# A change to a kernel

A Trainium2 kernel in Tile. Each change is traced through the code before it is run; then its result is given, and at the end why.

## The inputs

From the reference program:

~~~python
D_MODEL = 1024
BATCH = 1
SEQ = 512
DEPTH = 2
GRID_W = 64
CTX_LEN = 256
EPS = 1e-6
N_MIXERS = 3
POOL_SLOT, ATTN_SLOT, SGU_SLOT = 0, 1, 2
N_POOL_LAYERS = len(range(POOL_SLOT, DEPTH, N_MIXERS))
N_ATTN_LAYERS = len(range(ATTN_SLOT, DEPTH, N_MIXERS))
N_SGU_LAYERS = len(range(SGU_SLOT, DEPTH, N_MIXERS))
CTX_LAST_READER = max([i for i in range(DEPTH) if i % N_MIXERS == ATTN_SLOT], default=-1)
POOL_WINDOWS = (2, 4, 8, 16)
POOL_GROUPS = len(POOL_WINDOWS)
POOL_CH = D_MODEL // POOL_GROUPS
HEAD_DIM = 64
N_Q_HEADS = D_MODEL // HEAD_DIM
N_KV_HEADS = 4
Q_PER_KV = N_Q_HEADS // N_KV_HEADS
Q_DIM = N_Q_HEADS * HEAD_DIM
KV_DIM = N_KV_HEADS * HEAD_DIM
QKV_DIM = Q_DIM + 2 * KV_DIM
ROPE_THETA = 10000.0
ROPE_AXIS_DIM = HEAD_DIM // 2
Q_BLOCK = 128
CHUNK = 128
SGU_WIDTH = D_MODEL
SGU_CH = 128
SGU_GROUPS = SGU_WIDTH // SGU_CH
N_EXPERT_GROUPS = 4
EXPERTS_PER_GROUP = 4
N_EXPERTS = N_EXPERT_GROUPS * EXPERTS_PER_GROUP
TOPK_IN_GROUP = 2
D_EXPERT = 256
def setup_inputs(seed=0):
    out = dict(first_inputs(seed))
    for name, value in second_inputs(seed + 1).items():
        if name != "x":
            out[name + "_2"] = value
    return out
def setup_inputs(seed=0):
    import zlib
    import numpy as np
    out = dict(_drawn_inputs(seed))
    spreads = {}
    factors = {'norm1_g': 4.539,
     'pool_ls': 3.415,
     'attn_qg': 8.0,
     'attn_kg': 8.0,
     'moe_brg': 20.754,
     'moe_bre': 37.401,
     'norm2_g': 6.733,
     'pool_b': 3.188,
     'ffn_conv_b_2': 20.933,
     'norm_gains_2': 4.614}
    for name, (base, spread) in spreads.items():
        noise = np.random.default_rng([zlib.crc32(name.encode()), seed]).standard_normal(out[name].shape)
        drawn = base * np.exp(spread * noise) if base else spread * noise
        out[name] = __import__('jax').numpy.asarray(drawn.astype(out[name].dtype))
    for name, factor in factors.items():
        out[name] = (out[name] * factor).astype(out[name].dtype)
    return out
~~~

## The kernel

This version passes the check below. Parts that the changes do not touch are left out, as marked.

~~~python
import math
import numpy as np
import concourse.bass as bass
import concourse.mybir as mybir
from concourse.masks import make_identity
F32 = mybir.dt.float32
F32R = mybir.dt.float32r
F16 = mybir.dt.float16
BF16 = mybir.dt.bfloat16
I32 = mybir.dt.int32
AF = mybir.ActivationFunctionType
ALU = mybir.AluOpType
AX = mybir.AxisListType
ds = bass.ds
D = 1024
NCH = 8
T = 512
TC = 256
EPS = 1e-6
NEG = -1e30
NEXP = 16
# ... lines 22 to 36 left out
def build(tc, A, out, stop=None, dbg=None):
    nc = tc.nc
    V, S, G, PE = nc.vector, nc.scalar, nc.gpsimd, nc.tensor
    import contextlib
    es = contextlib.ExitStack()
    const = es.enter_context(tc.tile_pool(name="const", bufs=1))
# ... lines 43 to 46 left out
    t2p = es.enter_context(tc.tile_pool(name="t2", bufs=10))
    s8p = es.enter_context(tc.tile_pool(name="s8", bufs=10))
    smp = es.enter_context(tc.tile_pool(name="sm", bufs=1))
    psp = es.enter_context(tc.tile_pool(name="ps", bufs=8, space=bass.MemoryType.PSUM))
    drp = es.enter_context(tc.tile_pool(name="dr", bufs=1, space=bass.MemoryType.DRAM))
    ph = K()
    class phase:
        def __init__(self, **n):
            self.n = n
# ... lines 56 to 67 left out
    def PS(dt=F32):
        return psp.tile([128, 512], dt, tag="ps", name=nm("ps"))
# ... lines 70 to 78 left out
    def t2(dt=F32, n=512):
        return t2p.tile([128, 516], dt, tag="t2", name=nm("t2"))[:, 0:n]
    def s8r():
        return s8(F32R)
    def tv(shape, dt=F32):
        n = math.prod(shape)
        t = t2p.tile([128, 516 if dt == F32 else 1032], dt, tag="t2", name=nm("tv"))[:, 0:n]
        ax = "abcd"[: len(shape)]
        return t.rearrange(f"p ({' '.join(ax)}) -> p {' '.join(ax)}", **dict(zip(ax, shape)))
    def t2r():
        return t2p.tile([128, 516], F32R, tag="t2", name=nm("t2r"))[:, 0:512]
# ... lines 90 to 95 left out
    mm = PE.matmul
# ... lines 97 to 100 left out
    zero1 = const.tile([128, 1], F32, name="zero1")
    V.memset(zero1, 0.0)
    ones = const.tile([128, 1], F32, name="ones")
    V.memset(ones, 1.0)
    ones128 = const.tile([128, 128], F32, name="ones128")
    V.memset(ones128, 1.0)
    def vc(name, i=0, n=1):
        o = _VEC[name] + i
        return vec[:, o : o + n]
    def dump(name, ap):
        if dbg is not None and name in dbg:
            nc.sync.dma_start(dbg[name], ap)
    x = pers.tile([128, NCH, T], F32, name="x")
    xc = pers.tile([128, NCH, TC], F32, name="xc")
    for h in range(2):
        nc.sync.dma_start(x[:, 4 * h : 4 * h + 4, :], A["xT"][:, 4 * h : 4 * h + 4, :])
    def transpose(dst, src, idt=None):
        PE.transpose(dst, src, ident if idt is None else idt)
    epst = const.tile([128, 1], F32, name="epst")
    V.memset(epst, EPS)
    def rstd_from(ss, scale, shape, tag, o=None):
        wide_ = shape[1] > 32
        def tmp(sfx):
            return t2(n=shape[1]) if wide_ else sm(shape, tag=tag + sfx)
        r = tmp("_r")
        S.activation(r, ss, AF.Sqrt, scale=scale, bias=epst)
        y = tmp("_y")
        V.reciprocal(y, r)
        q = tmp("_q")
        V.scalar_tensor_tensor(q, y, -0.5, y, op0=ALU.mult, op1=ALU.mult)
        V.tensor_scalar(r, ss, scale, EPS, op0=ALU.mult, op1=ALU.add)
        V.tensor_tensor(q, q, r, op=ALU.mult)
        if o is None:
# ... lines 134 to 166 stand in the diff
        lo = lop.tile([128, 1024], F32R, tag="lo", name=nm("lo"))
        S.copy(hi[:, :n], raw)
        eng = G if nsplit[0] % 4 == 3 else V
        nsplit[0] += 1
        eng.tensor_tensor(lo[:, :n], raw, hi[:, :n], op=ALU.subtract)
        return hi, lo
    nraw = [0]
    ring = []
    def load_raw(src, n=2048):
        slots = [rawp] * 3
        if getattr(ph, "rawx", None) is not None:
            slots.append(ph.rawx)
        slots += ring
        pool = slots[nraw[0] % len(slots)]
        nraw[0] += 1
        raw = pool if pool in ring else pool.tile([128, 2048], F32, tag="raw", name=nm("raw"))
        d = nc.sync.dma_start(raw[:, :n], src)
        tc.keep_in_program_order(d)
        return raw
    def mm3(ps, ahi, alo, bhi, blo, start, stop):
        mm(ps, ahi, bhi, start=start, stop=False)
        mm(ps, ahi, blo, start=False, stop=False)
        mm(ps, alo, bhi, start=False, stop=stop)
    cs = const.tile([128, NCH, 32], F32, name="cs")
    V.memset(cs, 0.0)
    S.activation(cs[:, :, 0], vc("c", 0, 8), AF.Silu)
    S.activation(cs[:, :, 1], vc("c_ctx", 0, 8), AF.Silu)
    mod = [pers.tile([128, 48, 2], F32, name=f"mod{l}") for l in range(2)]
    def adaln_block(l, nb):
        adaln_mm(l, nb)
        adaln_end(l, nb)
    adps = {}
    def adaln_mm(l, nb):
        ps = adps[l, nb] = PS()
        for u in range(2):
            raw = load_raw(A["wmod"][l, nb, :, 2048 * u : 2048 * u + 2048])
            for kk in range(4):
                mm(ps[32 * kk : 32 * kk + 32, :], cs[:, 4 * u + kk, :], raw[:, 512 * kk : 512 * kk + 512],
                   start=(u == 0), stop=(u == 1), tile_position=(0, 32 * kk))
    def adaln_end(l, nb):
        ev = t2()
        S.copy(ev, adps.pop((l, nb)))
        pt = PS()
        for b in range(4):
            transpose(pt[:, b * 128 : b * 128 + 128], ev[:, b * 128 : b * 128 + 128])
        m = mod[l][:, 4 * nb : 4 * nb + 4, :]
        V.reduce_sum(m, pt.rearrange("p (b g r) -> p b r g", g=4, r=32)[:, :, 0:2, :], axis=AX.X)
        V.tensor_tensor(m, m, vc("b_mod", 48 * l + 4 * nb, 4).rearrange("p (b o) -> p b o", o=1).to_broadcast([128, 4, 2]),
                        op=ALU.add)
    def gain_mod(l, normname, chunk, r, tag):
        a = sm([128, 8], tag=tag)
        V.scalar_tensor_tensor(a, mod[l][:, 8 * chunk : 8 * chunk + 8, r], 1.0, vc(normname, 8 * l, 8),
                               op0=ALU.add, op1=ALU.mult)
        return a
    def shift(l, chunk, r):
        return mod[l][:, 8 * chunk : 8 * chunk + 8, r]
# ... lines 223 to 225 left out
    rows = [(x, T, 0), (xc, TC, 1)]
    corr = const.tile([128, 4, 16], F32, name="corr")
    S.dma_start(corr, A["corr"])
# ... lines 229 to 237 left out
    def stats(r):
        xr, n, _ = rows[r]
        ss = SumSq(n)
        for c in range(NCH):
            ss.add(xr[:, c, :])
        return ss
    def half_cols(r, h):
        a = sm([128, 4], tag=f"a1_{r}{h}")
        V.scalar_tensor_tensor(a, mod[0][:, 8 + 4 * h : 12 + 4 * h, r], 1.0, vc("norm1_g", 4 * h, 4),
                               op0=ALU.add, op1=ALU.mult)
        return a
    def half_gate(r, h):
        g_ = sm([128, 4], tag=f"gl{r}{h}")
        V.tensor_tensor(g_, mod[0][:, 16 + 4 * h : 20 + 4 * h, r], vc("pool_ls", 4 * h, 4), op=ALU.mult)
        b_ = sm([128, 4], tag=f"glb{r}{h}")
        V.tensor_tensor(b_, g_, vc("pool_b", 4 * h, 4), op=ALU.mult)
        return g_, b_
    rb, a1, gl, pooled = {}, {}, {}, {}
    ssq = [SumSq(T), SumSq(TC)]
    hps = {}
    def pool_pre(r, g):
        xr, n, _ = rows[r]
        hps[r, g] = []
        for k in range(2):
            c = 2 * g + k
            hp = wide()
            V.memset(hp[:, 0:8], 0.0)
            V.memset(hp[:, 8 + n : 16 + n], 0.0)
            tmp = t2()
            V.scalar_tensor_tensor(tmp[:, :n], xr[:, c, :], a1[r, c // 4][:, c % 4 : c % 4 + 1], rb[r][:, :n],
                                   op0=ALU.mult, op1=ALU.mult)
            S.activation(hp[:, 8 : 8 + n], tmp[:, :n], AF.Identity, bias=shift(0, 0, r)[:, c : c + 1])
            hps[r, g].append(hp)
    def pool_win(r, g):
# ... lines 272 to 277 stand in the diff
            lo_, hi_ = 0, n + 16
            for stp in range(g + 1):
# ... lines 280 to 295 stand in the diff
            ps_p.append(p)
        pooled[r, g] = ps_p
    def pool_back(r, g):
        xr, n, _ = rows[r]
        ps_p = pooled.pop((r, g))
        g_, b_ = gl[r, g // 2]
        for f in range(2):
            c = 2 * g + f
            ps = PS()
            for k in range(2):
                mm(ps[:, :n], poolw[:, (2 * g + k) * 256 + f * 128 : (2 * g + k) * 256 + f * 128 + 128],
                   ps_p[k][:, :n], start=(k == 0), stop=(k == 1))
            ev = t2()
            S.activation(ev[:, :n], ps[:, :n], AF.Identity, scale=g_[:, c % 4 : c % 4 + 1], bias=b_[:, c % 4 : c % 4 + 1])
            G.tensor_tensor(xr[:, c, :], xr[:, c, :], ev[:, :n], op=ALU.add)
    def pool_sq(r, g):
        for f in range(2):
            ssq[r].add(rows[r][0][:, 2 * g + f, :])
    rowi = const.tile([128, 128], F32, name="rowi")
    coli = const.tile([128, 1], F32, name="coli")
    rowi_i = t2p.tile([128, 516], I32, tag="t2", name="rowi_i")[:, 0:128]
    coli_i = t2p.tile([128, 516], I32, tag="t2", name="coli_i")[:, 0:1]
    G.iota(rowi_i, pattern=[[1, 128]], base=0, channel_multiplier=0)
    G.iota(coli_i, pattern=[[0, 1]], base=0, channel_multiplier=1)
    V.tensor_copy(rowi, rowi_i)
    V.tensor_copy(coli, coli_i)
    tri = const.tile([128, 128], BF16, name="tri")
    V.tensor_scalar(tri, rowi, coli, None, op0=ALU.is_gt)
    onesb = const.tile([128, 128], BF16, name="onesb")
    V.memset(onesb, 1.0)
    pri = const.tile([128, 4], F32, name="pri")
    V.tensor_scalar(pri, rowi[:, 0:4], -1.0, 4.0, op0=ALU.mult, op1=ALU.add)
# ... lines 328 to 335 left out
    def moe_start(l, segs, cap):
        st = K()
        st.l, st.cap = l, cap
        st.segs, st.ntb = [], 0
# ... lines 340 to 344 left out
        st.h2d = drp.tile([st.ntb * 128, D], F32, name=f"h2d{l}")
        st.ytok = drp.tile([2 * st.ntb * 128 + 128, D], F32, name=f"ytok{l}")
        st.LG = gsm([128, st.ntb, 20], tag="LG")
        st.wr = gsm([128, NCH, 32], tag="wr")
        S.dma_start(st.wr, A["wr"][:, l])
        st.trs = []
# ... lines 351 to 354 left out
    def moe_chunk(st, i, c):
# ... lines 356 to 362 left out
        mm(q.psl[32 * k : 32 * k + 32, : q.n], st.wr[:, c, :], hch(q, c), start=(c < 4), stop=(c >= 4),
           tile_position=(0, 32 * k))
    def moe_shift(st, i):
        q = st.segs[i]
        b2 = shift(st.l, 3, q.r)
        pc = PS()
        for c in range(NCH):
            mm(pc[:, 0:20], b2[:, c : c + 1].to_broadcast([128, 128]), st.wr[:, c, 0:20],
               start=(c == 0), stop=(c == NCH - 1))
        q.cst = gsm([128, 1, 20], tag=f"cst{i}")
        V.tensor_tensor(q.cst[:, 0, :], pc[:, 0:20], rbias[:, st.l, :], op=ALU.add)
        q.b2r = half("b2")
        for h_ in range(2):
            pt = PS()
            for c in range(4):
                transpose(pt[:, c * 128 : c * 128 + 128], b2[:, 4 * h_ + c : 4 * h_ + c + 1].to_broadcast([128, 128]))
            S.copy(q.b2r[:, 512 * h_ : 512 * h_ + 512], pt)
    def moe_close(st, i, ss):
        q = st.segs[i]
        n, nb = q.n, q.nb
        ev = t2()
        S.copy(ev[:, :n], q.psl[:, :n])
        q.rs = ss.compact(f"n2_{q.r}")
        pt = PS()
        for b in range(nb):
            transpose(pt[:, b * 128 : b * 128 + 128], ev[:, b * 128 : b * 128 + 128])
        lg = st.LG[:, q.tb0 : q.tb0 + nb, :]
        V.reduce_sum(lg, pt[:, :n].rearrange("p (b q m) -> p b m q", q=4, m=32)[:, :, 0:20, :], axis=AX.X)
        V.tensor_tensor(lg, lg, bc(q.rs.rearrange("p (b o) -> p b o", o=1), [128, nb, 20]), op=ALU.mult)
        V.tensor_tensor(lg, lg, bc(q.cst, [128, nb, 20]), op=ALU.add)
        def tr(b):
            ht = half("ht")
            for h_ in range(2):
                pt = PS()
                for c in range(4):
                    transpose(pt[:, c * 128 : c * 128 + 128], hch(q, 4 * h_ + c)[:, b * 128 : b * 128 + 128])
                S.activation(ht[:, 512 * h_ : 512 * h_ + 512], pt, AF.Copy, scale=q.rs[:, b : b + 1])
            G.tensor_tensor(ht, ht, q.b2r, op=ALU.add)
            G.dma_start(st.h2d[(q.tb0 + b) * 128 : (q.tb0 + b) * 128 + 128, :], ht)
        st.trs += [lambda b=b: tr(b) for b in range(nb)]
# ... lines 403 to 409 stand in the diff
        nblk = NEXP + nov
        N = ntb
        eb = ebase[cap]
        moe_tr(st, 2)
        gl_ = LG[:, :, 0:4]
        el_ = LG[:, :, 4:20]
        def first_max(src, tagp):
            m = gsm([128, N], tag=tagp + "m")
            V.reduce_max(m, src, axis=AX.X)
            oh = gsm([128, N, 4], tag=tagp + "o")
            V.tensor_tensor(oh, src, bc(m.rearrange("p (n o) -> p n o", o=1), [128, N, 4]), op=ALU.is_ge)
            V.tensor_tensor(oh, oh, bc(pri.rearrange("p (o j) -> p o j", o=1), [128, N, 4]), op=ALU.mult)
            m2 = gsm([128, N], tag=tagp + "p")
            V.reduce_max(m2, oh, axis=AX.X)
            V.tensor_tensor(oh, oh, bc(m2.rearrange("p (n o) -> p n o", o=1), [128, N, 4]), op=ALU.is_equal)
            return m, oh
        gm, goh = first_max(gl_, "g")
        prod = tv([N, 4, 4])
        V.tensor_tensor(prod, el_.rearrange("p n (g j) -> p n j g", j=4),
                        bc(goh.rearrange("p n (o g) -> p n o g", o=1), [128, N, 4, 4]), op=ALU.mult)
        ein = gsm([128, N, 4], tag="ein")
        V.reduce_sum(ein, prod, axis=AX.X)
        v1, oh1 = first_max(ein, "a")
        e2 = gsm([128, N, 4], tag="e2")
        V.scalar_tensor_tensor(e2, oh1, NEG, ein, op0=ALU.mult, op1=ALU.add)
        v2, oh2 = first_max(e2, "b")
        M = gsm([128, 2, N, 16], tag="M")
        for j, o_ in enumerate((oh1, oh2)):
            V.tensor_tensor(M[:, j].rearrange("p n (g i) -> p n g i", g=4),
                            bc(goh.rearrange("p n (g o) -> p n g o", o=1), [128, N, 4, 4]),
                            bc(o_.rearrange("p n (o i) -> p n o i", o=1), [128, N, 4, 4]), op=ALU.mult)
        Mb = gsm([128, N, 16], BF16, tag="Mb")
# ... lines 442 to 444 left out
        mm(psn[:, 0 : N * 16], tri, Mb.rearrange("p n e -> p (n e)"), start=True, stop=(N == 1))
        for b in range(N - 1):
            for b2_ in range(b + 1, N):
                mm(pos_ps[:, b2_, :], onesb, Mb[:, b, :], start=False, stop=(b == N - 2 and b2_ == N - 1))
        pcn = PS()
        for b in range(N):
            mm(pcn[:, 0:16], onesb, Mb[:, b, :], start=(b == 0), stop=(b == N - 1))
# ... lines 452 to 459 left out
        V.reduce_sum(nob, nobc, axis=AX.X)
        inc = gsm([128, 16], tag="inc")
        V.tensor_tensor_scan(inc, nob, zero1.to_broadcast([128, 16]), 0.0, op0=ALU.add, op1=ALU.add)
        ovb = gsm([128, 16], tag="ovb")
        V.tensor_tensor(ovb, inc, nob, op=ALU.subtract)
# ... lines 465 to 469 left out
        V.tensor_scalar(sl, pos, float(cap), None, op0=ALU.is_ge)
        V.tensor_tensor(sl, sl, bc(ovb.rearrange("p (o e) -> p o e", o=1), [128, N, 16]), op=ALU.mult)
        V.tensor_tensor(pos, pos, bc(eb[:, 0:16].rearrange("p (o e) -> p o e", o=1), [128, N, 16]), op=ALU.add)
        V.tensor_tensor(sl, sl, pos, op=ALU.add)
# ... lines 474 to 476 left out
        V.reduce_sum(slf, pm, axis=AX.X)
# ... lines 478 to 481 left out
        V.reduce_sum(blk, ge, axis=AX.X)
        lo_f = gsm([128, 2, N], tag="lo_f")
        V.scalar_tensor_tensor(lo_f, blk, -float(cap), slf, op0=ALU.mult, op1=ALU.add)
        V.tensor_scalar(lo_f, lo_f, float(cap), None, op0=ALU.add)
# ... lines 486 to 491 left out
        for j in range(2):
            ohr = t2p.tile([128, 1032], F16, tag="t2", name=nm("ohr"))[:, 0 : N * 128].rearrange("p (n r) -> p n r", r=128)
            V.tensor_tensor(ohr, bc(rowi.rearrange("p (o r) -> p o r", o=1), [128, N, 128]),
                            bc(lo_f[:, j, :].rearrange("p (n o) -> p n o", o=1), [128, N, 128]), op=ALU.is_equal)
            for b in range(N):
                mm(ptab[:, 0 : 2 * nblk], ohr[:, b, :], ohb[:, j * N + b].rearrange("p a n -> p (a n)"),
# ... lines 498 to 530 left out
        def gather_rows(dst, col):
            G.indirect_dma_start(out=dst, out_offset=None, in_=h2d[:, :],
                                 in_offset=bass.IndirectOffsetOnAxis(ap=col, axis=0))
        def scatter_rows(col, src):
            G.indirect_dma_start(out=ytok[:, :], out_offset=bass.IndirectOffsetOnAxis(ap=col, axis=0),
# ... lines 536 to 557 left out
        def gate_up(e):
            xx = xs_.pop(e)
            pg = PS()
            for u in range(2):
                for s_, (hi, lo) in enumerate(wgu.pop((e, u))):
# ... lines 563 to 567 left out
            sg = t2()
# ... lines 569 to 595 left out
        def diags():
            for i in range(N // 2):
                t = t2()
                G.tensor_tensor(t.rearrange("p (n t) -> p n t", n=4),
# ... lines 600 to 606 left out
        for e in range(NEXP + 1):
            if e + 1 < NEXP:
# ... lines 609 to 611 left out
            if e < NEXP:
# ... lines 613 to 615 left out
            if e + 3 < NEXP:
# ... lines 617 to 621 left out
            if e == NEXP - 2:
                diags()
            for f in side.get(e, ()):
                f()
        nov_r = nc.values_load(ovi[0:1, nov : nov + 1], min_val=0, max_val=nov)
        with tc.For_i(0, nov_r, 1) as i:
            eid = nc.sync.value_load(ovi[0:1, ds(i, 1)], min_val=0, max_val=15)
            ic = gsm([128, 1], I32, tag="ic")
            nc.sync.dma_start(ic[0:cap, :], idx[0:cap, ds(i + NEXP, 1)])
            oc = gsm([128, 1], I32, tag="oc")
            nc.sync.dma_start(oc[0:cap, :], dst[0:cap, ds(i + NEXP, 1)])
# ... lines 633 to 642 left out
            for u in range(2):
                raw = rawp.tile([128, 2048], F32, tag="raw", name=nm("raw"))
                nc.sync.dma_start(raw, A["mgu"][l, ds(eid, 1), :, 2048 * u : 2048 * u + 2048].rearrange("a p c -> p (a c)"))
                for kk in range(4):
                    k = 4 * u + kk
                    mm(pg[0:cap, :], xt[:, k * cap : k * cap + cap], raw[:, 512 * kk : 512 * kk + 512],
                       start=(k == 0), stop=(k == 7))
            sg = t2()
            S.activation(sg[0:cap, 0:256], pg[0:cap, 0:256], AF.Silu)
            V.tensor_tensor(sg[0:cap, 256:512], sg[0:cap, 0:256], pg[0:cap, 256:512], op=ALU.mult)
            pt = PS()
            for k in range(2):
                transpose(pt[:, k * cap : k * cap + cap], sg[0:cap, 256 + k * 128 : 384 + k * 128], ident[0:cap, 0:cap])
            hh = t2()
            S.copy(hh[:, 0 : 2 * cap], pt[:, 0 : 2 * cap])
            raw = rawp.tile([128, 2048], F32, tag="raw", name=nm("raw"))
            nc.sync.dma_start(raw, A["mdn"][l, ds(eid, 1)].rearrange("a p c -> p (a c)"))
            yt = s8()
            for nb_ in range(2):
                py = PS()
                for k in range(2):
                    mm(py[0:cap, :], hh[:, k * cap : k * cap + cap],
                       raw[:, 1024 * k + 512 * nb_ : 1024 * k + 512 * nb_ + 512], start=(k == 0), stop=(k == 1))
                S.copy(yt[0:cap, 512 * nb_ : 512 * nb_ + 512], py[0:cap, :])
            scatter_rows(oc[0:cap, :], yt[0:cap, 0:1024])
        left.clear()
        ring.clear()
        todo = [(q, b) for q in segs[::-1] for b in range(q.nb)]
        def fetch(q, b):
            y = s8()
            tb = q.tb0 + b
            nc.sync.dma_start(y.rearrange("p (j d) -> p j d", j=2),
                              ytok[0 : 2 * NT, :].rearrange("(j t) d -> t j d", j=2)[tb * 128 : tb * 128 + 128])
            return y
        ys = [fetch(*a) for a in todo]
        for i, (q, b) in enumerate(todo):
            y = ys[i]
            per = 512 // q.n
# ... lines 681 to 687 stand in the diff
                reg = q.bank[c // per][:, (c % per) * q.n : (c % per) * q.n + q.n]
                for j in range(2):
                    mm(reg[:, b * 128 : b * 128 + 128], y[:, 1024 * j + c * 128 : 1024 * j + c * 128 + 128],
                       dw[2 * (q.tb0 + b) + j], start=(j == 0), stop=(j == 1))
                if b == q.nb - 1:
                    V.scalar_tensor_tensor(q.xr[:, c, :], reg, g2[:, c : c + 1], q.xr[:, c, :], op0=ALU.mult, op1=ALU.add)
                    if chunk:
                        chunk(q.r, c)
# ... lines 696 to 703 stand in the diff
    for b in range(6):
        V.tensor_scalar(tidc[:, b : b + 1], coli, 128.0 * b, None, op0=ALU.add)
    tidc2, spill = {}, {}
    for n_ in (6, 4):
        t_ = const.tile([128, 2 * n_, 2], F32, name=f"tidc2_{n_}")
        for j in range(2):
            V.tensor_copy(t_[:, n_ * j : n_ * j + n_, 0], tidc[:, 0:n_])
            V.tensor_scalar(t_[:, n_ * j : n_ * j + n_, 1], tidc[:, 0:n_], 128.0 * n_ * j + 1.0, None, op0=ALU.add)
        tidc2[n_] = t_
        p_ = const.tile([128, 1], F32, name=f"spill{n_}")
        V.tensor_scalar(p_, coli, 256.0 * n_ + 1.0, None, op0=ALU.add)
# ... lines 715 to 765 stand in the diff
    if stop == "pool":
        phs.close()
        es.close()
        return
    class Slabs:
        def __init__(self, nch, n=T):
            self.n = n
            self.per = 2048 // n
            nt = -(-nch // self.per)
            self.h = [s8r() for _ in range(nt)]
            self.l = [s8r() for _ in range(nt)]
        def _ap(self, ts, c):
            o = (c % self.per) * self.n
            return ts[c // self.per][:, o : o + self.n]
        def hi(self, c):
            return self._ap(self.h, c)
        def lo(self, c):
            return self._ap(self.l, c)
        def __call__(self, c):
            return self.hi(c), self.lo(c)
    def norm_split(r, ss):
        xr, n, _ = rows[r]
        rbp = bcast(ss.compact(f"n1_{r}"), n)
        a_ = gain_mod(1, "norm1_g", 1, r, f"a1_{r}")
        b_ = shift(1, 0, r)
        h = Slabs(NCH, n)
        for c in range(NCH):
            tmp = t2()
            V.scalar_tensor_tensor(tmp[:, :n], xr[:, c, :], a_[:, c : c + 1], rbp[:, :n], op0=ALU.mult, op1=ALU.mult)
            S.activation(h.hi(c), tmp[:, :n], AF.Identity, bias=b_[:, c : c + 1])
            V.scalar_tensor_tensor(h.lo(c), tmp[:, :n], b_[:, c : c + 1], h.hi(c), op0=ALU.add, op1=ALU.subtract)
        return h
    later = lambda l, nb: lambda: adaln_block(l, nb)
# ... lines 799 to 806 stand in the diff
    dump("sb0", xc)
    if stop == "moe0":
        es.close()
        return
    def units(kc):
        o, k = [], 0
        while k < kc:
            o.append((k, min(4, kc - k)))
            k += 4
        return o
    def nothing():
        pass
    def gemm_fm(wsrc, blocks, kc, rhs, consume, n=T, fill=nothing, first=None):
        us = units(kc)
        for nb in blocks:
            banks = [None] * 4
            for ui, (k0, nk) in enumerate(us):
                raw = load_raw(wsrc(nb)[:, k0 * 512 : (k0 + nk) * 512], nk * 512)
                parts = []
                for s_ in range(nk // 2):
                    hi, lo = split_w(raw[:, 1024 * s_ : 1024 * s_ + 1024])
                    for kk in range(2):
                        parts.append((k0 + 2 * s_ + kk, hi, lo, kk * 512))
                def one(f, part):
                    k, hi, lo, o = part
                    if banks[f] is None:
                        banks[f] = PS()
                    sl_ = slice(o + f * 128, o + f * 128 + 128)
                    bh, bl = rhs(k)
                    mm3(banks[f][:, :n], hi[:, sl_], lo[:, sl_], bh, bl, k == 0, k == kc - 1)
                if ui == len(us) - 1:
                    for f in range(4):
                        for part in parts:
                            one(f, part)
                        if first is not None:
                            first()
                            first = None
# ... lines 844 to 868 left out
    def gemm_tm(wsrc, blocks, kc, lhs, ntb, consume, fill=nothing, first=None):
        us = units(kc)
        for nb in blocks:
            banks = [PS() for _ in range(ntb)]
            for ui, (k0, nk) in enumerate(us):
# ... lines 874 to 884 left out
                if last:
                    for tb in range(ntb):
                        for part in parts:
                            one(tb, part)
                        if first is not None:
                            first()
                            first = None
# ... lines 892 to 902 left out
    rope = t2().rearrange("p (t a e) -> p t a e", a=2, e=64)
# ... lines 904 to 917 left out
    def head_rstd(ps, nh):
        w = nh * 64
        q = t2()
        S.activation(q[:, :w], ps[:, :w], AF.Square)
        v = sm([128, nh], tag=f"hv{nh}")
        V.reduce_sum(v, q[:, :w].rearrange("p (h e) -> p h e", e=64), axis=AX.X)
        return rstd_from(v, 1.0 / 64, [128, nh], f"hn{nh}")
    def head_norm(ps, nh, rs=None, eng=V):
        w = nh * 64
        if rs is None:
            rs = head_rstd(ps, nh)
        qn = t2()
        eng.tensor_tensor(qn[:, :w].rearrange("p (h e) -> p h e", e=64), ps[:, :w].rearrange("p (h e) -> p h e", e=64),
                          bc(rs.rearrange("p (h o) -> p h o", o=1), [128, nh, 64]), op=ALU.mult)
        return qn
    def apply_rope(dst, qn, nh, j, tb, eng=V):
        w = nh * 64
        ra = t2()
        eng.tensor_tensor(ra[:, :w].rearrange("p (h e) -> p h e", e=64), qn[:, :w].rearrange("p (h e) -> p h e", e=64),
                          bc(rc[:, j, tb : tb + 1, :], [128, nh, 64]), op=ALU.mult)
        rb_ = t2()
        for hf in range(2):
# ... lines 940 to 942 left out
            eng.tensor_tensor(dst_, src, bc(tbl, [128, nh, 2, 16]), op=ALU.mult)
        G.tensor_tensor(dst, ra[:, :w], rb_[:, :w], op=ALU.add)
    def kv_out(tb0, lat):
        def f(nb, tb, ps):
            qn = head_norm(ps, 4)
            if lat:
                apply_rope(kview[:, tb0 + tb, :], qn, 4, 1, tb)
            else:
                V.tensor_tensor(kview[:, tb0 + tb, :].rearrange("p (h e) -> p h e", e=64),
                                qn[:, 0:256].rearrange("p (h e) -> p h e", e=64),
                                bc(qkg[:, 1:2, :], [128, 4, 64]), op=ALU.mult)
            S.copy(vview[:, tb0 + tb, :], ps[:, 256:512])
        return f
    def q_rest(nb, tb, src, rs, eng):
        qn = head_norm(src, 8, rs, eng)
        qr = t2()
        apply_rope(qr, qn, 8, 0, tb, eng)
# ... lines 960 to 962 left out
        G.tensor_tensor(q4[:, :, 64:128], qv, q4[:, :, 0:64], op=ALU.subtract)
    qlater = {}
    def q_out(nb, tb, ps):
# ... lines 966 to 969 left out
        rs = gsm([128, 8], tag=f"qrs{tb}")
        V.tensor_copy(rs, head_rstd(ps, 8))
        S.copy(raw, ps)
        qlater[tb] = (raw, rs)
    KTs, QTs = {}, {}
    def k_stack(kvh):
# ... lines 976 to 979 left out
        G.tensor_copy(kv4[:, :, 64:128], kv4[:, :, 0:64])
        G.tensor_tensor(kv4[:, :, 128:192], ksrc, kv4[:, :, 0:64], op=ALU.subtract)
        G.memset(kv4[:, :, 192:256].bitcast(F32), 0.0)
# ... lines 983 to 990 left out
    gemm_tm(wq, [1], 8, lat_h, 4, q_out, first=lambda: k_stack(0))
# ... lines 992 to 1011 left out
    def scores(t):
# ... lines 1013 to 1016 left out
        mm(pa, qsl, KT[:, 0:512], start=True, stop=False)
        mm(pa, qsl, KT[:, 768:1280], start=False, stop=True)
        mm(pb[:, 0:256], qsl, KT[:, 512:768], start=True, stop=False)
        mm(pb[:, 0:256], qsl, KT[:, 1280:1536], start=False, stop=True)
# ... lines 1021 to 1056 left out
    def pv(t):
# ... lines 1058 to 1063 left out
        for kc in range(6):
            mm(po[o : o + 64, qb * 128 : qb * 128 + 128], vview[:, kc, (hd // 4) * 64 : (hd // 4) * 64 + 64],
               PT[:, kc * 128 : kc * 128 + 128], start=(kc == 0), stop=(kc == 5), tile_position=(0, o))
    nrm = {}
    def norm_a(c):
# ... lines 1069 to 1072 left out
        rdx = t2()
# ... lines 1074 to 1076 left out
    def norm_b(c):
# ... lines 1078 to 1081 left out
        rdb = t2()
        S.copy(rdb, pr_)
        V.tensor_tensor(och(c), po_.pop(c), rdb, op=ALU.mult)
    for i in range(3):
        k_trans(0, i)
    q_trans(0)
    NT_ = 64
    LT, LV = 2, 3
    for t in range(NT_ + LV + 3):
        if t < NT_:
            scores(t)
        if 0 <= t - LT < NT_:
            p_trans(t - LT)
            p_evac_b(t - LT)
        if t < NT_:
            maxima(t)
        if 0 <= t - LT < NT_:
            p_evac_a(t - LT)
        if t < NT_:
            exps(t)
        u = t - LV
        if 0 <= u < NT_:
            pv(u)
            if u % 8 == 7:
                norm_a(u // 8)
        if u >= 8 and u % 8 == 1:
            norm_b(u // 8 - 1)
        if t < NT_:
            hd, qb = divmod(t, 4)
            if qb == 2 and hd < 15:
                q_trans(hd + 1)
            kv, w = divmod(t, 16)
            if kv < 3 and w == 5:
# ... lines 1115 to 1122 stand in the diff
    phs.enter_context(phase(rawx=1, g=1))
    mst = moe_start(1, rows[:1], 96)
    moe_shift(mst, 0)
    g1 = shift(1, 2, 0)
    ss1 = SumSq(T)
    def wo_out(c, ps):
        V.scalar_tensor_tensor(x[:, c, :], ps, g1[:, c : c + 1], x[:, c, :], op0=ALU.mult, op1=ALU.add)
        moe_chunk(mst, 0, c)
        ss1.add(x[:, c, :])
    def split_to(src):
        ph_, pl_ = t2r(), t2r()
        S.copy(ph_, src)
        V.tensor_tensor(pl_, src, ph_, op=ALU.subtract)
        return ph_, pl_
    gemm_8(A["wo"], 8, lambda k: split_to(och(k)), wo_out)
    dump("xa1", x)
    if stop == "attn":
        phs.close()
        es.close()
        return
    def gains(i, j, c):
        return vc("gains", 32 * i + 8 * j + c)
    def split_x(c, h, i, j):
        S.activation(h.hi(c), x[:, c, :], AF.Copy, scale=gains(i, j, c))
        V.scalar_tensor_tensor(h.lo(c), x[:, c, :], gains(i, j, c), h.hi(c), op0=ALU.mult, op1=ALU.subtract)
    ring.extend(s8() for _ in range(4))
    hs.clear()
    def to_block2(r, c):
        if c == 0:
            hs["h"] = Slabs(NCH)
        split_x(c, hs["h"], 0, 0)
    moe_close(mst, 0, ss1)
    moe_run(mst, {0: [later(1, 10)], 1: [later(1, 11)]}, chunk=to_block2, done=lambda r, ss: hs.update(ss=ss))
    phs.close()
    dump("xb1", x)
    if stop == "moe1":
        es.close()
        return
    def token_factor(ss, tag):
        rs = ss.compact(tag)
        rbp = bcast(rs, T)
        rb_ = smp.tile([128, T], F32, tag="rb4", name=nm("rbs"))
        S.copy(rb_, rbp)
        return rs, rb_
    class Mout:
        def __init__(self):
            self.t = [s8(), s8()]
            self.ss = SumSq(T)
        def ch(self, c):
            return self.t[c // 4][:, (c % 4) * 512 : (c % 4) * 512 + 512]
        def take(self, c, ps):
# ... lines 1174 to 1183 stand in the diff
            if nxt:
                split_x(c, h, *nxt)
                ss.add(x[:, c, :])
            else:
                nc.sync.dma_start(out[:, c, :], x[:, c, :])
        return h, ss
    def conv_ffn(i, h, ss):
        tf = {}
        def first():
            tf["b"] = token_factor(ss, "ff")[1]
        prod = [s8() for _ in range(6)]
        def pch(k):
            return prod[k // 4][:, (k % 4) * 512 : (k % 4) * 512 + 512]
        gate = {}
        def conv(ch, ps):
            w = lambda t_: vc("conv_w", 132 * i + 44 * t_ + ch)
            hh = t2()
            V.tensor_tensor(hh[:, 0:T], ps, tf["b"], op=ALU.mult)
            a = t2()
            S.activation(a[:, 0:T], hh[:, 0:T], AF.Identity, scale=w(2), bias=vc("conv_b", 44 * i + ch))
            V.scalar_tensor_tensor(a[:, 1:T], hh[:, 0 : T - 1], w(1), a[:, 1:T], op0=ALU.mult, op1=ALU.add)
            V.scalar_tensor_tensor(a[:, 2:T], hh[:, 0 : T - 2], w(0), a[:, 2:T], op0=ALU.mult, op1=ALU.add)
            return a
        def take(nb, f, ps):
            ch = _ff_chunk(nb, f)
            a = conv(ch, ps)
            if f < 2:
                S.activation(a[:, 0:T], a[:, 0:T], AF.Silu)
                gate[f] = a
            else:
                V.tensor_tensor(pch(2 * nb + f - 2), gate[f - 2][:, 0:T], a[:, 0:T], op=ALU.mult)
        gemm_fm(lambda nb: A["up"][i, nb], range(11), 8, h, take, first=first)
        def rhs(k):
            ph_, pl_ = t2r(), t2r()
            S.copy(ph_[:, 0:T], pch(k))
            V.tensor_tensor(pl_[:, 0:T], pch(k), ph_[:, 0:T], op=ALU.subtract)
            return ph_[:, 0:T], pl_[:, 0:T]
# ... lines 1221 to 1225 left out
    h, ss = hs["h"], hs["ss"]
    tf = {}
    def first():
        tf["c"], tf["b"] = token_factor(ss, "sb")
# ... lines 1230 to 1252 left out
    def sb_front(qd, ti):
# ... lines 1254 to 1256 left out
        for (pl, hh), qb, o in tiles[ti]:
# ... lines 1258 to 1261 left out
            mm(pz[:, o : o + n], qq, kk, start=True, stop=True)
        s1 = ph.t2x.tile([128, 516], F32, tag="t2x", name=nm("s1"))[:, 0:512] if ti < 6 else t2()
        s2 = t2()
        S.activation(s1, pz, AF.Sigmoid, scale=-0.125)
        S.activation(s2, pz, AF.Sigmoid, scale=0.125)
        sc = t2(n=516)
        for si, (hd, qb, o) in enumerate(tiles[ti]):
            n = (qb + 1) * 128
            dg = slice(o + qb * 128, o + qb * 128 + 128)
            for tl, fv in ((s1, 1.0), (s2, 0.0)):
                G.affine_select(out=tl[:, dg], in_=tl[:, dg], pattern=[[-1, 128]], compare_op=ALU.is_gt,
                                fill=fv, base=0, channel_multiplier=1)
            so = o + si
            G.memset(sc[:, so + n : so + n + 1], 1.0)
# ... lines 1276 to 1279 left out
    def sb_trans(qd, pl, ti):
        pt = PS()
        at = t2()
# ... lines 1283 to 1290 left out
    def sb_values(qd, pl, hh):
# ... lines 1292 to 1296 left out
        for kb in range(4):
# ... lines 1298 to 1300 left out
            mm(po[64 * hh : 64 * hh + 64, kb * 128 : 512], vt, at[:, o : o + n],
# ... lines 1302 to 1305 left out
    for qd in range(4):
        for j, ti in enumerate(order):
# ... lines 1308 to 1317 left out
        def f():
            for _ in range(per):
                if len(work) - len(steps) < n:
                    steps.pop(0)()
        return f
    gemm_tm(lambda nb: A["sbqkv"][nb], range(4, 6), 8, hl, 4, v_out, first=first)
# ... lines 1324 to 1350 left out
    h, ss = sandwich(m, 0, 1, (0, 2))
    dump("xc0", x)
    m = conv_ffn(0, h, ss)
    h, ss = sandwich(m, 0, 3, (1, 0))
# ... lines 1355 to 1360 left out
    def first():
        tf["c"], tf["b"] = token_factor(ss, "dl")
# ... lines 1363 to 1368 left out
    for g in range(3):
        pb_ = PS()
        mm(pb_[0:8, 0:384], relb[:, 8 * g : 8 * g + 8], oh[:, g, :], start=True, stop=True)
        bv = t2()
# ... lines 1373 to 1389 left out
    def dil_gemm(g, fill=nothing, hook=None):
# ... lines 1391 to 1397 left out
        gemm_fm(lambda nb: A["dilqkv"][nb], [g, 3 + g], 8, h, qk_out, first=hook, fill=fill)
# ... lines 1399 to 1407 left out
    def dil_steps(g):
# ... lines 1409 to 1418 left out
        def scores(hd):
# ... lines 1420 to 1425 left out
            for tl in tiles:
                pz = PS()
                for qb, o, n in tl:
                    k1 = qb * 128 + 128
                    mm(pz[:, o : o + n], qh[:, qb * 128 : qb * 128 + 128], kh[:, k1 - n : k1], start=True, stop=True)
                st = t2()
# ... lines 1432 to 1449 left out
        def trans(hd):
            ats[hd] = []
            for ti, (tl, st) in enumerate(zip(tiles, sts.pop(hd))):
# ... lines 1453 to 1456 left out
                at = t2()
                (S.copy if (hd + ti) % 2 else V.tensor_copy)(at[:, 0:w], pt[:, 0:w])
                ats[hd].append(at)
        def values(hd):
# ... lines 1461 to 1464 left out
            for tl, at in zip(tiles, ats.pop(hd)):
                for qb, o, n in tl:
                    for j in range(n // 128):
                        kb = qb + 1 - n // 128 + j
                        mm(po[64 * hh : 64 * hh + 64, qb * 128 : qb * 128 + 128],
# ... lines 1470 to 1481 left out
    class Feed:
        def __init__(self, steps, skip=0):
            self.steps = list(steps)
            self.skip = skip
# ... lines 1486 to 1493 left out
    dil_gemm(0, hook=first)
    rsp = sm([128, 4], tag="rsp")
    rbt = t2()
# ... lines 1497 to 1532 left out
        V.tensor_tensor(wg[g], wg[g], rds, op=ALU.mult)
    oS = Slabs(4)
    ots = {}
    def comb_a(c):
        ots[c] = []
        for g in range(3):
            wx = t2()
# ... lines 1540 to 1547 left out
    def comb_b(c):
        a, b_, d = ots.pop(c)
        G.tensor_tensor(a, a, b_, op=ALU.add)
        V.tensor_tensor(a, a, d, op=ALU.add)
        S.copy(byres(oS.hi(c)), res(a))
        V.tensor_tensor(byres(oS.lo(c)), res(a), byres(oS.hi(c)), op=ALU.subtract)
# ... lines 1554 to 1560 left out
    h, ss = sandwich(m, 1, 1, (1, 2))
    dump("xc1", x)
    m = conv_ffn(1, h, ss)
# ... lines 1564 to 1572 left out
def _cols(v):
    return np.ascontiguousarray(v.reshape(-1, 128).T)
# ... lines 1575 to 1579 left out
def layout(i):
    f = {k: np.asarray(v) for k, v in i.items()}
    o = {}
    o["xT"] = np.ascontiguousarray(f["x"][0].T.reshape(8, 128, T).transpose(1, 0, 2))
    o["ctxT"] = np.ascontiguousarray(f["ctx"][0].T.reshape(8, 128, TC).transpose(1, 0, 2))
# ... lines 1585 to 1612 left out
    t = np.arange(T)
# ... lines 1614 to 1618 left out
    corr = np.ones((128, 4, 16), np.float32)
    for g in range(4):
        w = 2 << g
        for t in range(8):
            corr[:, g, t] = w / float(min(t + w // 2, T) - max(t - w // 2, 0))
            tt = T - 8 + t
            corr[:, g, 8 + t] = w / float(min(tt + w // 2, T) - max(tt - w // 2, 0))
    o["corr"] = corr
    oh = np.zeros((33, 3, 384), np.float32)
    for g, (step, r, mx) in enumerate(((1, 1, 128), (1, 4, 127), (4, 4, 127))):
# ... lines 1629 to 1633 left out
def kernel(**inputs):
# ... lines 1635 to 1642 left out
    out = nc.dram_tensor("out_0_dram", (128, 8, T), F32, kind="ExternalOutput").ap()
# ... lines 1644 to 1647 left out
    return np.ascontiguousarray(got.transpose(1, 0, 2).reshape(D, T).T)[None]
~~~

## The check

Each version is built for the chip and then run in the instruction-level simulator with its race detector on. The run must end, and the outputs must be finite and agree with the reference within bounds. A version can fail by a data race, a semaphore race, a deadlock, NaN or inf, wrong values, a read of memory that it has not written, or a refusal by the build. The simulator fills memory that was never written with NaN and refuses most reads of bytes that still belong to an earlier tile. Tile gives a tile its slot at its first write; tiles of one tag take their slots in the order in which the code first writes them, while other ready work may be reordered; a deadlock over slots is found when the kernel is built.

## Change 1, to the kernel above

~~~diff
--- before.py
+++ after.py
@@ -134,33 +134,31 @@
             o = sm(shape, tag=tag + "_o")
         V.scalar_tensor_tensor(o, q, 1.5, y, op0=ALU.add, op1=ALU.mult)
         return o
-    def rms_compact(acc, n, tag):
-        nb = n // 128
-        ps = PS()
-        for b in range(nb):
-            mm(ps[:, b : b + 1], acc[:, b * 128 : b * 128 + 128], ones, start=True, stop=True)
-        return rstd_from(ps[:, :nb], 1.0 / D, [128, nb], tag)
     def bcast(r, n):
         ps = PS()
         for b in range(n // 128):
             transpose(ps[:, b * 128 : b * 128 + 128], r[:, b : b + 1].to_broadcast([128, 128]))
         return ps
     class SumSq:
-        def __init__(self, n, eng=None):
-            self.acc = t2()
-            self.n = n
-            self.first = True
-            self.eng = eng or V
+        def __init__(self, n, engs=(V, G)):
+            self.n, self.engs, self.acc, self.k = n, engs, {}, 0
         def add(self, ap):
-            if self.first:
-                S.activation(self.acc[:, : self.n], ap, AF.Square)
-                self.first = False
+            i = self.k % len(self.engs)
+            self.k += 1
+            if i not in self.acc:
+                self.acc[i] = t2()
+                S.activation(self.acc[i][:, : self.n], ap, AF.Square)
             else:
                 q = t2()
                 S.activation(q[:, : self.n], ap, AF.Square)
-                self.eng.tensor_tensor(self.acc[:, : self.n], self.acc[:, : self.n], q[:, : self.n], op=ALU.add)
+                self.engs[i].tensor_tensor(self.acc[i][:, : self.n], self.acc[i][:, : self.n], q[:, : self.n], op=ALU.add)
         def compact(self, tag):
-            return rms_compact(self.acc, self.n, tag)
+            nb, na = self.n // 128, len(self.acc)
+            ps = PS()
+            for b in range(nb):
+                for i in range(na):
+                    mm(ps[:, b : b + 1], self.acc[i][:, b * 128 : b * 128 + 128], ones, start=(i == 0), stop=(i == na - 1))
+            return rstd_from(ps[:, :nb], 1.0 / D, [128, nb], tag)
     nsplit = [0]
     def split_w(raw, n=1024):
         hi = hip.tile([128, 1024], F32R, tag="hi", name=nm("hi"))
@@ -272,6 +270,7 @@
         xr, n, _ = rows[r]
         w = 2 << g
         ps_p = []
+        E = G if r else V
         for k in range(2):
             hp = hps[r, g][k]
             cur = hp
@@ -280,16 +279,16 @@
                 nx = wide()
                 if stp == 0:
                     lo_ += 1
-                    V.tensor_tensor(nx[:, lo_:hi_], cur[:, lo_ - 1 : hi_ - 1], cur[:, lo_:hi_], op=ALU.add)
+                    E.tensor_tensor(nx[:, lo_:hi_], cur[:, lo_ - 1 : hi_ - 1], cur[:, lo_:hi_], op=ALU.add)
                 else:
                     dlt = 1 << (stp - 1)
                     lo_ += dlt
                     hi_ -= dlt
-                    V.tensor_tensor(nx[:, lo_:hi_], cur[:, lo_ - dlt : hi_ - dlt], cur[:, lo_ + dlt : hi_ + dlt],
+                    E.tensor_tensor(nx[:, lo_:hi_], cur[:, lo_ - dlt : hi_ - dlt], cur[:, lo_ + dlt : hi_ + dlt],
                                     op=ALU.add)
                 cur = nx
-            V.tensor_tensor(cur[:, 8:16], cur[:, 8:16], corr[:, g, 0:8], op=ALU.mult)
-            V.tensor_tensor(cur[:, n : n + 8], cur[:, n : n + 8], corr[:, g, 8:16], op=ALU.mult)
+            E.tensor_tensor(cur[:, 8:16], cur[:, 8:16], corr[:, g, 0:8], op=ALU.mult)
+            E.tensor_tensor(cur[:, n : n + 8], cur[:, n : n + 8], corr[:, g, 8:16], op=ALU.mult)
             p = t2()
             V.scalar_tensor_tensor(p[:, :n], cur[:, 8 : 8 + n], 1.0 / w, hp[:, 8 : 8 + n],
                                    op0=ALU.mult, op1=ALU.subtract)
@@ -403,7 +402,7 @@
     def moe_tr(st, n):
         for _ in range(min(n, len(st.trs))):
             st.trs.pop(0)()
-    def moe_run(st, side={}, after={}, chunk=None, done=None):
+    def moe_run(st, side={}, chunk=None, done=None):
         l, segs, cap, ntb, LG, h2d, ytok = st.l, st.segs, st.cap, st.ntb, st.LG, st.h2d, st.ytok
         NT = ntb * 128
         nov = (2 * NT) // cap
@@ -681,7 +680,7 @@
             g2 = shift(l, 5, q.r)
             if b == 0:
                 q.bank = {}
-                ss = SumSq(q.n, G)
+                ss = SumSq(q.n)
             for c in range(NCH):
                 if c // per not in q.bank:
                     q.bank[c // per] = PS()
@@ -696,8 +695,6 @@
                     ss.add(q.xr[:, c, :])
             if b == q.nb - 1:
                 done(q.r, ss)
-            for f in after.get(i, ()):
-                f()
     rowi1 = const.tile([128, 32], F32, name="rowi1")
     V.tensor_scalar(rowi1, rowi[:, 0:32], 1.0, None, op0=ALU.add)
     tidc = const.tile([128, 6], F32, name="tidc")
@@ -715,51 +712,50 @@
         spill[n_] = p_
     sss = [stats(0)]
     adaln_block(0, 0)
-    rb[0] = bcast(rms_compact(sss[0].acc, T, "n1_0"), T)
+    rb[0] = bcast(sss[0].compact("n1_0"), T)
     sss.append(stats(1))
     adaln_block(0, 2)
     for r in range(2):
         a1[r, 0] = half_cols(r, 0)
     seq = [(0, 0), (0, 1), (1, 0), (1, 1), (0, 2), (0, 3), (1, 2), (1, 3)]
     pool_pre(*seq[0])
-    rb[1] = bcast(rms_compact(sss[1].acc, TC, "n1_1"), TC)
+    rb[1] = bcast(sss[1].compact("n1_1"), TC)
     mst = moe_start(0, rows, 128)
-    adorder = [4, 1, 3, 5, 8, 9, 6, 7, 10, 11]
+    adorder = [4, 1, 3, 5, 8, 9, 6, 7]
     ready = []
     for i in range(len(seq) + 2):
-        if i < len(adorder):
+        if 1 <= i <= 8:
+            adaln_end(0, adorder[i - 1])
+        if i == 1:
+            for r in range(2):
+                gl[r, 0] = half_gate(r, 0)
+        if i == 3:
+            for r in range(2):
+                a1[r, 1] = half_cols(r, 1)
+        if i == 4:
+            for r in range(2):
+                gl[r, 1] = half_gate(r, 1)
+        if i < 8:
             adaln_mm(0, adorder[i])
+        if 1 <= i <= len(seq):
+            pool_back(*seq[i - 1])
         if i + 1 < len(seq):
             pool_pre(*seq[i + 1])
         if i < len(seq):
             pool_win(*seq[i])
-        if 1 <= i <= len(seq):
-            pool_back(*seq[i - 1])
         if i >= 2:
             pool_sq(*seq[i - 2])
             ready.append(seq[i - 2])
-        if i < len(adorder):
-            adaln_end(0, adorder[i])
-        if i == 0:
-            for r in range(2):
-                gl[r, 0] = half_gate(r, 0)
-        if i == 2:
-            for r in range(2):
-                a1[r, 1] = half_cols(r, 1)
-        if i == 3:
-            for r in range(2):
-                gl[r, 1] = half_gate(r, 1)
         if i >= 6:
             for _ in range(min(3, len(ready))):
                 r, g = ready.pop(0)
                 for c in (2 * g, 2 * g + 1):
                     moe_chunk(mst, r, c)
-        if i == 7:
+        if i == 8:
             moe_shift(mst, 0)
-            moe_shift(mst, 1)
-        if i == 8:
             moe_close(mst, 0, ssq[0])
             moe_tr(mst, 2)
+            moe_shift(mst, 1)
     moe_close(mst, 1, ssq[1])
     dump("xa0", x)
     dump("sa0", xc)
@@ -799,8 +795,9 @@
     hs = {}
     def to_layer1(r, ss):
         hs[r] = norm_split(r, ss)
-    moe_run(mst, {2: [later(1, 0)], 4: [later(1, 2)], 6: [later(1, 1)], 8: [later(1, 3)]},
-            {i: [later(1, 4 + i)] for i in range(4)}, done=to_layer1)
+    side = {2 + 2 * i: [later(*b)] for i, b in enumerate([(1, 0), (1, 2), (1, 1), (1, 3), (0, 10), (0, 11)])}
+    side[NEXP] = [later(1, 4), later(1, 5), later(1, 6)]
+    moe_run(mst, side, done=to_layer1)
     hx, hc = hs[0], hs[1]
     phs.close()
     dump("xb0", x)
@@ -1115,8 +1112,8 @@
                 k_stack(kv + 1)
             if kv < 3 and w in (8, 9, 11):
                 k_trans(kv + 1, {8: 0, 9: 1, 11: 2}[w])
-            if t in (20, 36):
-                adaln_block(1, 8 + t // 36)
+            if t in (20, 36, 52):
+                adaln_block(1, 7 + t // 20)
             if t < 28 and t % 7 == 3:
                 q_rest(1, t // 7, *qlater[t // 7], G)
     phs.close()
@@ -1174,10 +1171,10 @@
             self.ss.add(ps)
             V.tensor_copy(self.ch(c), ps)
     def sandwich(m, i, j, nxt):
-        rs = rms_compact(m.ss.acc, T, "sw")
+        rs = m.ss.compact("sw")
         rbp = bcast(rs, T)
         h = Slabs(NCH) if nxt else None
-        ss = SumSq(T, G) if nxt else None
+        ss = SumSq(T) if nxt else None
         for c in range(NCH):
             V.scalar_tensor_tensor(m.ch(c), m.ch(c), gains(i, j, c), rbp, op0=ALU.mult, op1=ALU.mult)
             V.tensor_tensor(x[:, c, :], x[:, c, :], m.ch(c), op=ALU.add)
~~~

### Trace

1. Hunks in order.
 - Hunk 1: `rms_compact` goes. `SumSq` holds up to two `t2` accumulators (V, G), allocated at their first `add`, and `compact` sums them in one PSUM bank.
 - Hunks 2 and 3: `pool_win` runs its adds and `corr` multiplies on G when r is 1.
 - Hunks 4 to 6: `moe_run` loses `after`, and its `ss` uses two engines.
 - Hunk 7: the pool loop is rotated. `adaln_mm` is one trip ahead of `adaln_end`, `pool_back` comes first, `adorder` has 8 entries and `moe_shift` moves.
 - Hunk 8: `side` is built anew for layer 0.
 - Hunk 9: the attention loop calls `adaln_block(1, 7 + t // 20)` at t = 20, 36, 52.
 - Hunk 10: `sandwich` uses the new `SumSq`.

2. `compact`, n = 512. For b = 0 the matmuls are i = 0 with start and i = 1 with stop, both on column 0; then column 1, and so on. Can the start of column 1 damage column 0? The Trainium skill's PSUM page says that the first matmul of a group clears the written bits of the whole bank on its quadrants, but not the data. Column 0 has had both matmuls by then, and its group is never resumed. Within column 1, i = 0 sets the bit and i = 1 adds. The nesting `for b` outside `for i` closes this. The eight adds per statistic go alternately to 0 and 1, so both accumulators exist.

3. Engine legality. `Mout.take` calls `self.ss.add(ps)` with a PSUM operand. Does G touch it? The reader of `ap` is `S.activation(q..., ap, AF.Square)`; G only sees `self.acc[i]` and `q`, both from `t2p` in SBUF. Closed. In `pool_win` G sees `nx`, `cur` and `corr`; `corr` is in `const`, and `cur` starts as `hp`, which G could read only from SBUF. `V.memset(hp...)` and `S.activation(hp...)` write it. The body of `wide` is left out, but 16 + 512 columns of F32 exceed a 2 KiB PSUM bank, which the `ps` tile cannot hold. The scaled subtract into `p` stays on V. Tile orders the crossings between V and G, including a GpSimd instruction that follows another one on the same data.

4. Slots of `t2`, ten of them. In the pool loop, `ssq` holds 4, `pooled` holds 2 (`pool_back(i-1)` now runs before `pool_win(i)`, where 4 could be live before), and `tmp`, `ev` and `q` are brief. That sums to about 8 or 9. In the combine of layer 0, `diags` makes N // 2 = 3 tiles, plus 2 accumulators, `q` and `tmp`: 7. In `conv_ffn`, the 2 accumulators of `ss` end at `first()`, before the gates are written. The remaining question is the gemm that feeds `Mout.take` and `wo_out`: with 4 parts of `t2r` pairs kept, 8 + 2 + 1 would be 11. The body of `gemm_8` is left out, so this count cannot be formed and stays an open risk.

5. Pool loop by hand. Block nb writes `mod[0][:, 4nb : 4nb+4]`.
 - i = 0: `adaln_mm` of 4; `pool_pre` of (0,1), chunks 2 and 3, uses blocks 0 and 2, which are finished before the loop.
 - i = 1: end of 4, columns 16 to 19, then `half_gate(r, 0)`, then `pool_back(0,0)`. Correct.
 - i = 2: end of 1, columns 4 to 7.
 - i = 3: end of 3, columns 12 to 15, then `half_cols(r, 1)`; `pool_pre` of (0,2) needs `a1[0,1]` and shift columns 4 and 5. Both written.
 - i = 4: end of 5, then `half_gate(r, 1)`; its first use is `pool_back(0,2)` at i = 5.
 - i = 5, 6: end of 8, then 9; the chunks start after the end of 9 at i = 6.
 - i = 7, 8: end of 6, then 7, before `moe_shift(mst, 0)` at i = 8.
 `adaln_mm` runs for i = 0..7 and `adaln_end` for 1..8, so every `adps` key is popped once.

6. Chunks before closing. `ready` gives three at i = 6 and three at i = 7, which reaches seq[5] = (0,3). Then `moe_close(mst, 0)` at i = 8 has all eight chunks of r = 0. `moe_shift(mst, 1)` follows at i = 8, and `moe_close(mst, 1)` comes after the loop. PSUM: `rb[0]`, `rb[1]`, one `adps` and two `psl` make 5 long-lived banks of 8 at most. Closed.

7. Layer 0 blocks 10 and 11, dropped from `adorder`. `side` has keys 2, 4, 6, 8, 10, 12 with (1,0), (1,2), (1,1), (1,3), (0,10), (0,11). The reader `g2 = shift(l, 5, q.r)`, columns 40 to 47, comes after the expert loop. `side[NEXP]` is key 16, and `range(NEXP + 1)` reaches 16, so (1,4), (1,5), (1,6) run. `norm_split` needs layer 1 columns 0 to 15, blocks 0 to 3: all present.

8. Layer 1 blocks by count. The old code gave 0 to 3 in `side`, 4 to 7 in `after`, 8 and 9 in attention, 10 and 11 in the second `moe_run`. The new code has 0 to 6 up to attention, so attention must give 7, 8 and 9. By hand, `7 + t // 20`:
 - t = 20: 20 // 20 = 1, block 8.
 - t = 36: 36 // 20 = 1, block 8 again.
 - t = 52: 52 // 20 = 2, block 9.
 Block 7 is not among them. The second write of block 8 repeats the same values and is harmless.

9. Does anything read block 7? It would write `mod[1][:, 28:32, :]`. After attention, `moe_shift(mst, 0)` takes `b2 = shift(st.l, 3, q.r)`, which is `mod[1][:, 24:32, 0]`. For c = 4 to 7 the matmul reads `b2[:, c : c + 1].to_broadcast([128, 128])`, columns 28 to 31. The transposes of `h_ = 1` read them too.

10. Could another line fill them? `mod` is a tile in `pers` with no memset, and its printed writers are the two instructions in `adaln_end`. The removed `after` dictionary was the only printed call that gave (1,7); the left-out lines are unchanged. The reduction and bias add of block 6 stop at column 27, those of block 8 start at 32. The bytes are therefore unwritten at the first matmul of `moe_shift` with c = 4.

11. Weighing. The missing block is certain on every schedule and is met right after the attention phase. The unwritten bytes are NaN in the simulator, so NaN in the logits would be a consequence of the same read. The slot count of step 4 is only possible and unproved. The forecast is a read of never-written memory, `mod[1]` columns 28 to 31, caused by `7 + t // 20` giving 8, 8, 9.

Verdict before the run: it reads memory that it has not written, or goes out of bounds (chance of passing: 3 in 100).

### Result

The version read memory that it had not written, or went out of bounds.

~~~text
RuntimeError: Attempt to read data for sbuf tensor mod1_108 (id: 16) accessed memory that's uninitialized
~~~

## Trying a fix

Steps 8 to 10 found this. The message's `mod1_108` is the layer 1 tile `mod[1]`; (id: 16) is the tensor's number, not a column. Columns 28 to 31 stay unwritten because `7 + t // 20` never gives block 7. A repair can map t = 20, 36, 52 to 7, 8, 9.

~~~diff
--- before.py
+++ after.py
@@ -1114,5 +1114,5 @@
                 k_trans(kv + 1, {8: 0, 9: 1, 11: 2}[w])
             if t in (20, 36, 52):
-                adaln_block(1, 7 + t // 20)
+                adaln_block(1, 6 + t // 16)
             if t < 28 and t % 7 == 3:
                 q_rest(1, t // 7, *qlater[t // 7], G)
~~~

The quotients of 20, 36 and 52 by 16 are 1, 2 and 3, so the calls give blocks 7, 8 and 9, and with 0 to 6 before and 10 and 11 in the second `moe_run` every column of `mod[1]` is written before its reader. The number of calls, tiles and banks is unchanged. What remains is a fault that the first one hid after the attention phase. Chance of passing: 88 in 100.

The patched version passed the check.

The pass confirms that giving `adaln_block` the values 7, 8 and 9 removes the refused read, and that no second fault stood behind it in this check; the patched version was not run on a chip. The patch cures the fault: it computes the missing block and adds no wait or call. It gives up nothing of the change. The slot doubt about `gemm_8` did not turn into a failure. No other printed place needs mending.

## Why change 1 failed

The simulator refuses most reads of SBUF bytes that nothing has written; the message shows this rule at work. Before the change the `after` dictionary, with `later(1, 4 + i)` for i up to 3, wrote block 7 ahead of the attention phase.

The message names no instruction, so the matmul at c = 4 in `moe_shift` is the likely refused read. By the code a chip would be harmed too (not run): half of the second layer's MoE shift would never be computed, and whatever the bytes held would enter the router constant and the token rows.

The trace in hindsight. The forecast was right. Step 8 decided it by evaluating the index at all three values of t, and steps 9 and 10 tied the missing block to its reader and ruled out another printed writer; these hold. Step 4 could not form the `t2` count for `gemm_8` because its body is left out; the patched version keeps those allocations and passes the build's slot check, so the suspected shortage was not a second fault. Step 3 inferred the memory space of `wide` from its size. The G operands and the one-bank sums in `compact` also stand unchanged in the patched version, which settles them for the check only.

To carry over. When blocks of precomputed data are redistributed over several call sites, evaluate each index expression at every value that its guard admits, and check that the union covers every block before its first reader.
